# A change to a kernel

A Trainium2 kernel in raw Bass. Each change is traced through the code before it is run; then its result is given, and at the end why.

## The inputs

From the reference program:

~~~python
D_MODEL = 1024
BATCH = 1
SEQ = 512
DEPTH = 2
CHUNK = 64
N_MIXERS = 2
RWKV_HEAD = 64
RWKV_HEADS = D_MODEL // RWKV_HEAD
DECAY_LORA = 64
AAA_LORA = 64
MV_LORA = 32
GATE_LORA = 160
GN_EPS = 64e-5
CONV_WIDTH = 31
FFN_CONV_WIDTH = 3
D_FF = 2816
MEM_TOKENS = 256
XATTN_HEADS = 4
XATTN_HEAD_DIM = D_MODEL // XATTN_HEADS
NORM_EPS = 1e-6
LN_EPS = 1e-5
DEPTH_2 = 1
Q_BLOCK = 128
GLA_HEADS = 4
GLA_DK = 64
GLA_DV = 128
GLA_LOWRANK = 16
GLA_TAU = 16.0
FOX_HEADS = 8
FOX_HD = 64
CONV_W = 3
EPS = 1e-6
GLA_WIDTH = GLA_HEADS * GLA_DV
FOX_WIDTH = FOX_HEADS * FOX_HD
IN_SPLITS = (GLA_HEADS * GLA_DK, GLA_HEADS * GLA_DK, GLA_WIDTH, GLA_WIDTH, GLA_LOWRANK,
             FOX_WIDTH, FOX_WIDTH, FOX_WIDTH, FOX_HEADS, D_MODEL, D_MODEL)
IN_COLS = sum(IN_SPLITS)
IN_OFFSETS = tuple(int(v) for v in np.cumsum(IN_SPLITS)[:-1])
_drawn_inputs = setup_inputs
def setup_inputs(seed=0):
    out = dict(first_inputs(seed))
    for name, value in second_inputs(seed + 1).items():
        if name != "x":
            out[name + "_2"] = value
    return out
def setup_inputs(seed=0):
    import zlib
    import numpy as np
    out = dict(_drawn_inputs(seed))
    spreads = {}
    factors = {'mem_norm_g': 4.211,
     'norm_xattn_g': 6.365,
     'rwkv_w1': 2.908,
     'rwkv_w2': 2.832,
     'rwkv_ln_b': 3.326,
     'conv_b_in': 4.234,
     'conv_ln_b': 4.352,
     'conv_b_out': 2.736,
     'norm_mix_g_2': 3.566,
     'gla_alpha_b_2': 3.462,
     'gla_out_norm_g_2': 8.0,
     'fox_q_norm_g_2': 8.0,
     'fox_k_norm_g_2': 8.0,
     'gate_b_2': 3.801,
     'norm_ffn_g_2': 12.033,
     'conv_b_2': 16.646,
     'norm_final_g_2': 7.821}
    for name, (base, spread) in spreads.items():
        noise = np.random.default_rng([zlib.crc32(name.encode()), seed]).standard_normal(out[name].shape)
        drawn = base * np.exp(spread * noise) if base else spread * noise
        out[name] = __import__('jax').numpy.asarray(drawn.astype(out[name].dtype))
    for name, factor in factors.items():
        out[name] = (out[name] * factor).astype(out[name].dtype)
    return out
~~~

## The kernel

This version passes the check below. Parts that the changes do not touch are left out, as marked.

~~~python
from contextlib import ExitStack
import numpy as np
import concourse.bass as bass
from concourse import mybir
F32 = mybir.dt.float32
F32R = mybir.dt.float32r
ALU = mybir.AluOpType
ACT = mybir.ActivationFunctionType
AX = mybir.AxisListType
P = 128
D = 1024
KT = D // P
T = 512
MEM = 256
# ... lines 15 to 17 left out
SLOTS = 4
CH = 64
NCH = T // CH
CONVW = 31
HALF = 256
# ... lines 23 to 36 left out
UNIT0 = {}
_u = 0
for _name, _n in STREAM:
    UNIT0[_name] = _u
# ... lines 41 to 97 left out
class Chain:
    def __init__(self, eng, sem):
        self.eng, self.sem, self.base, self.n, self.at = eng, sem, 0, 0, None
    def step(self, ins):
        ins.then_inc(self.sem, 1)
        self.n += 1
    def wait(self, back=0):
        v = self.base + self.n - back
        self.eng.wait_ge(self.sem, v if self.at is None else self.at + v)
    def enter(self, i, stride):
        self.base, self.n, self.at = self.base + self.n, 0, i * stride
    def leave(self, rounds, stride):
        assert self.n == stride, (self.n, stride)
        self.base, self.n, self.at = self.base + stride * rounds, 0, None
# ... lines 112 to 118 left out
    def norm(self, stage, split=True):
        n = KT if split else 0
        self.take(stage, sq=KT, rstd=1, split=n, val=n)
    def __call__(self, stage, what):
        return self.first[stage, what]
def build_program(nc, dram):
    plan = Plan()
# ... lines 126 to 132 left out
        plan.take(stage, tile=n)
# ... lines 134 to 172 left out
    with ctx:
# ... lines 174 to 176 left out
        def at(name, shape, dtype, offset):
            assert offset + size(shape) <= nc.sbuf_usable_end, (name, offset)
            return nc.alloc_sbuf_tensor_at(name, shape, dtype, offset=offset)
# ... lines 180 to 183 left out
        def sem(name):
            return ctx.enter_context(nc.semaphore(name))
# ... lines 186 to 191 left out
        acth = place("acth", [P, KT, T], F32R)
        actl = place("actl", [P, KT, T], F32R)
# ... lines 194 to 198 left out
        tmp = place("tmp", [P, 2, T])
        sq_at = cursor[0]
        sq = place("sq", [P, 2, T])
        rstd_at = cursor[0]
        rstd = place("rstd", [P, T])
        zone = cursor[0]
        ident, ones, blk64 = (common[:, j * P:(j + 1) * P] for j in range(3))
        b_eps, b_ln, b_gn, b_rn, b_q, b_eps2 = (eps[:, j:j + 1] for j in range(6))
# ... lines 207 to 209 left out
        def pc(name, k=0):
            c = k + PCOL[name]
            return par[:, c:c + 1] if isinstance(c, int) else par[:, bass.ds(c, 1)]
        cursor[0] = zone
        seqs = place("seqs", [P, 5, 16, 4, CH])
        seq = {n: seqs[:, j] for j, n in enumerate("wakrv")}
        v_at = cursor[0] - 16384
        yx_at = cursor[0]
        mixl = {0: place("mixl", [P, KT, T], F32R), 1: actl, 2: at("mixl_a", [P, KT, T], F32R, zone + 16384)}
        mixh = {0: at("mixh", [P, KT, T], F32R, v_at), 1: acth, 2: at("mixh_w", [P, KT, T], F32R, zone)}
        MIX_TO = {"k": 1, "w": 2, "r": 0, "a": 2, "g": 2, "v": 1}
        bsel = at("bsel", [P, 4, P], F32, rstd_at)
        gmidh = place("gmidh", [P, 2, T], F32R)
        gmidl = place("gmidl", [P, 2, T], F32R)
        mid_at = cursor[0]
        bonus = place("bonus", [8, 2, T])
        midh, midl = at("midh", [P, T], F32R, mid_at), at("midl", [P, T], F32R, mid_at + 2048)
        mid_all, gmid_all = at("mid_all", [P, T], F32, mid_at + 2048), at("gmid_all", [P, 2, T], F32, mid_at - 4096)
        plast = place("plast", [P, 16, 4])
        selk = place("selk", [P, 4, 8])
        kk, cs = (at("prep_" + n, [P, 4, T], F32, xt_at + 8192 * j) for j, n in enumerate(("kk", "cs")))
        pp, pi = (at("prep_" + n, [P, 2, T], F32, yx_at + 4096 * j) for j, n in enumerate(("pp", "pi")))
        pt = at("prep_pt", [P, 2, T], F32, tmp_at)
        room = [[act_at, act_at + 32768], [yx_at, yx_at + 16384], [xt_at, xt_at + 16384], [tmp_at, tmp_at + 10240]]
        def core(name, shape):
            r = next(r for r in room if r[0] + size(shape) <= r[1])
            r[0] += size(shape)
            return at("core_" + name, shape, F32, r[0] - size(shape))
        def both(name, *shape):
            return [core(f"{name}{g}", [P, *shape, CH]) for g in range(2)]
        c_core = place("c_core", [P, 7, CH])
        m_n16, m_a, m_be, ident64 = c_core[:, 0, :], c_core[:, 1:4, :], c_core[:, 4:6, :], c_core[:, 6, :]
        ND, AN0, CC, AT, TF, XX, UU, SS, VS = (both(n, 4) for n in ("nd", "an", "cc", "at", "tf", "x", "u", "s", "vs"))
# ... lines 243 to 251 stand in the diff
        vtok = place("vtok", [P, 2, D])
        delta1 = place("delta1", [P, 2, T])
        smax, snegm, ssum, srec = (place("soft_" + n, [P, 4, 4]) for n in ("max", "negm", "sum", "rec"))
        cursor[0] = zone + 32768
        mem = place("mem", [P, KT, MEM])
        memh = place("memh", [P, KT, MEM], F32R)
        query = place("query", [P, KT, T])
        prob = place("prob", [P, 2, 4, MEM])
        probt = place("probt", [P, 2, 2, T])
        assert cursor[0] == yx_at
        cursor[0] = yx_at + 2048
# ... lines 263 to 265 left out
        headl = at("headl", [P, KT, T], F32R, zone + 32768)
        cursor[0] = zone
# ... lines 268 to 271 left out
        delta2 = at("delta2", [P, 2, T], F32, cu_at)
        acc_y, acc_x = (at("acc_" + n, [P, T], F32, cu_at + 8256 + 2048 * j) for j, n in enumerate("yx"))
        cursor[0] = zone + 49152
# ... lines 275 to 305 left out
        fpt = at("fox_pt", [P, 2, 10 * P], F32, zone + 10240)
        yh, yl = at("yh", [P, KT, T], F32R, zone), at("yl", [P, KT, T], F32R, zone + 16384)
        delta4 = at("delta4", [P, 2, T], F32, zone + 32768)
# ... lines 309 to 312 left out
        bank = [psum[:, i, :] for i in range(8)]
        raw_in = [sem(f"raw_in{i}") for i in range(SLOTS)]
        x_in = [sem(f"x_in{j}") for j in range(4)]
        par_in, common_in, selk_in, ccore_in, cpost_in, xagain_in = (
            sem(n) for n in ("par_in", "common_in", "selk_in", "ccore_in", "cpost_in", "xagain_in"))
        split_hi = sem("split_hi")
        split_done = sem("split_done")
        units_used = sem("units_used")
        tile_full = sem("tile_full")
        evacuated = sem("evacuated")
# ... lines 323 to 325 left out
        val_ready, hi_ready, lo_ready = sem("val_ready"), sem("hi_ready"), sem("lo_ready")
        mid_split = sem("mid_split")
        x_ready = sem("x_ready")
        sum_mm, acc_ready = sem("sum_mm"), sem("acc_ready")
        dve_chain, act_chain = sem("dve_chain"), sem("act_chain")
        bsel_in, kss_ready, rn_ready, bsel_mm, kk_ready = (
            sem(n) for n in ("bsel_in", "kss_ready", "rn_ready", "bsel_mm", "kk_ready"))
        scan_ready, decay_ready = sem("scan_ready"), sem("decay_ready")
# ... lines 334 to 341 stand in the diff
        vt_mm, vt_ready = sem("vt_mm"), sem("vt_ready")
        sc_mm, smax_ready, p_exp, p_ready = sem("sc_mm"), sem("smax_ready"), sem("p_exp"), sem("p_ready")
        pt_mm, pt_v, pt_a = sem("pt_mm"), sem("pt_v"), sem("pt_a")
        conv_ready, gate_ready = sem("conv_ready"), sem("gate_ready")
        diag_ready, tap_mm, tap_ready = sem("diag_ready"), sem("tap_mm"), sem("tap_ready")
        pad_ready, sig_ready, glu_ready, u_ready, mean_mm, uc_ready = (
            sem(n) for n in ("pad_ready", "sig_ready", "glu_ready", "u_ready", "mean_mm", "uc_ready"))
# ... lines 349 to 358 left out
        UC = SLOTS
        SC = 2
        def numbered(names, per=1, first=()):
            done = list(first) + [(what, c + ahead) for c in range(-1, NCH) for what, ahead in names
                                  if 0 <= c + ahead < NCH and (what, c + ahead) != ("S", NCH - 1)]
            return {step: per * (n + 1) for n, step in enumerate(done)}
        IN_AT = numbered((("M2", 1), ("M4", 1), ("M8", 1), ("T4", 1), ("S", 0), ("AM", 1), ("T32", 1), ("KM", 1)), 2)
        X_AT = numbered((("X", 0), ("U", 0), ("N", 2), ("Y", 0), ("TT", 1), ("T32", 1), ("Z", 1), ("T64", 1)), 2, [("N", 0)])
        ACT_AT = numbered((("M2", 1), ("X", 0), ("M4", 1), ("U", 0), ("M8", 1), ("Y", 0), ("TT", 1), ("AM", 1),
                           ("Z", 1), ("KM", 1), ("AN", 2)), 1, [("AN", 0)])
        DVE_AT = numbered((("M4", 1), ("M8", 1), ("T4", 1), ("S", 0), ("CC", 1), ("N", 2), ("T32", 1), ("BE", 1), ("T64", 1)),
# ... lines 370 to 380 left out
        def _(sp):
            for j in range(4):
                sp.dma_start(xt[:, 2 * j:2 * j + 2, 1:T + 1], dram["x"][:, 2 * j:2 * j + 2, :]).then_inc(x_in[j], 16)
            sp.dma_start(common[:, :], dram["c_common"]).then_inc(common_in, 16)
            sp.dma_start(par[:, :], dram["par"]).then_inc(par_in, 16)
            sp.dma_start(selk[:, :, :], dram["c_prep"].rearrange("p (k h) -> p k h", k=4)).then_inc(selk_in, 16)
            sp.dma_start(c_core[:, :, :], dram["c_core"].rearrange("p (k t) -> p k t", t=CH)).then_inc(ccore_in, 16)
            with sp.Fori(0, UNITS // SLOTS) as i:
                for s in range(SLOTS):
                    sp.wait_ge(split_done, i * SLOTS + s + 1)
                    sp.dma_start(raw[:, s, :], dram["weights"][i * SLOTS + s]).then_inc(raw_in[s], 16)
        @block.gpsimd
        def _(pool):
# ... lines 394 to 416 left out
            pool.sem_inc(split_done, UC)
# ... lines 418 to 432 left out
        def _(pe):
# ... lines 434 to 436 left out
            def product(out, slot, b, hi, lo, start, stop, rows=slice(0, P)):
                w_h, w_l = wh[rows, slot, b * P:(b + 1) * P], wl[rows, slot, b * P:(b + 1) * P]
                for w, m, first, last in ((w_h, hi, start, False), (w_h, lo, False, False), (w_l, hi, False, stop)):
                    for n in range(0, out.shape[1], HALF):
                        ins = pe.matmul(out[:, n:n + HALF], w, m[:, n:n + HALF], start=first and n == 0,
                                        stop=last and n + HALF >= out.shape[1])
                return ins
            def split_unit(u):
                pe.wait_ge(split_done, u + 1 + UC)
            def free_bank(t):
                pe.wait_ge(evacuated, t + 1)
            def part(stage, k):
                pe.wait_ge(lo_ready, plan(stage, "split") + k + 1 + SC)
            def dense(stage, source, hi, lo, n=T, units=None, skip=0, also=None):
                u0, t0 = UNIT0[stage] + skip, plan(stage, "tile") + skip
# ... lines 452 to 475 left out
            def down(stage, source, hi, lo):
                u0, t0 = UNIT0[stage], plan(stage, "tile")
# ... lines 478 to 513 left out
            u, t0, f0 = UNIT0["w2a2"], plan("w2a2", "tile"), plan("w2a2", "full")
# ... lines 515 to 624 left out
            def core_round(i, c, n):
# ... lines 626 to 663 left out
                for g in range(2):
                    if n:
                        pe.wait_ge(core_a[g], when(ACT_AT, "M4", i, 1))
                        pe.wait_ge(core_v[g], when(DVE_AT, "M4", i, 1))
# ... lines 668 to 676 left out
                for g in range(2):
                    if n:
                        pe.wait_ge(core_a[g], when(ACT_AT, "M8", i, 1))
                        pe.wait_ge(core_v[g], when(DVE_AT, "M8", i, 1))
# ... lines 681 to 695 left out
                for g in range(2):
                    if c:
                        pe.wait_ge(core_a[g], when(ACT_AT, "Y", i, 0))
                        pe.wait_ge(core_v[g], when(DVE_AT, "S", i, 0))
                    else:
                        pe.wait_ge(core_v[g], when(DVE_AT, "T4", i, 1))
# ... lines 702 to 706 left out
                def keys_free(g):
                    if n > 1:
                        pe.wait_ge(core_v[g], when(DVE_AT, "N", i, 2))
                    else:
                        pe.wait_ge(core_v[g], when(DVE_AT, "CC", i, 1))
# ... lines 712 to 723 left out
                pe.wait_ge(core_v[0], when(DVE_AT, "T32", i, 1))
# ... lines 725 to 730 left out
                pe.wait_ge(core_v[1], when(DVE_AT, "T32", i, 1))
# ... lines 732 to 749 left out
            for g in range(2):
                for q in range(4):
                    core_n(g, q, lambda q: seq["a"][:, 8 * g, q, :], lambda q: seq["w"][:, 8 * g, q, :])
            core_round(-1, 0, 2)
            with pe.Fori(0, NCH - 2) as i:
                core_round(i, 2, 2)
            core_round(NCH - 2, 2, 1)
            core_round(NCH - 1, 2, 0)
# ... lines 758 to 790 stand in the diff
            def values_by_token(l):
                for mt in range(2):
                    for c in range(2):
                        for j in range(4):
                            ins = pe.transpose(bank[4 + 2 * mt + c][:, j * P:(j + 1) * P],
                                               vals[:, 4 * c + j, mt * P:(mt + 1) * P], ident)
                        ins.then_inc(vt_mm, 1)
# ... lines 798 to 804 left out
            def attention(l):
# ... lines 806 to 812 left out
                if l == 0:
                    dense("q0", "norm_x0", acth, actl, units=4)
# ... lines 815 to 830 left out
                for h in range(4):
# ... lines 832 to 846 left out
                    for dt in range(2):
# ... lines 848 to 852 left out
                        ins.then_inc(tile_full, 1)
# ... lines 854 to 899 left out
            def hybrid():
# ... lines 901 to 1041 left out
                u0, t0 = UNIT0["branch"], plan("branch", "tile")
# ... lines 1043 to 1066 left out
        def _(act):
# ... lines 1068 to 1071 left out
            def weight_high(u, i=None, per=SLOTS):
                if isinstance(i, int):
                    u, i = u + i * per, None
                    if u >= UNITS:
                        return
                s = u % SLOTS
                if i is None:
                    act.wait_ge(units_used, u + 1)
                    act.wait_ge(raw_in[s], 16 * (u // SLOTS) + 16)
                else:
                    act.wait_ge(units_used, i * per + (u + 1))
                    act.wait_ge(raw_in[s], i * (16 * (per // SLOTS)) + (16 * (u // SLOTS) + 16))
                    hold()
                act.activation(wh[:, s, :], raw[:, s, :], ACT.Identity).then_inc(split_hi, 1)
# ... lines 1086 to 1115 left out
            def high_part(stage, to, n=T, count=KT):
                g0, v0 = plan(stage, "split"), plan(stage, "val")
# ... lines 1118 to 1123 left out
            def bank_of(t):
                return bank[t % 4]
            def used(stage, j=0):
                act.wait_ge(units_used, UNIT0[stage] + j + 1 + UC)
            def seq_tile(stage, i, name, j):
                used(stage, i)
                act.activation(seq[name][:, 8 * (j // 4):8 * (j // 4) + 8, j % 4, :],
                               bank_of(plan(stage, "tile") + i).rearrange("p (c t) -> p c t", t=CH),
                               ACT.Identity).then_inc(evacuated, 1)
                weight_high(UNIT0[stage] + i + SLOTS)
# ... lines 1134 to 1138 left out
            def deltas(stage, buf, per, bias=None, skip=0, count=8):
                t0, x0 = plan(stage, "tile"), plan(stage, "x") + skip
                with act.Fori(0, count // 4) as i:
                    for s in range(4):
# ... lines 1143 to 1145 left out
                        act.activation(buf[:, s % 2, :], bank_of(t0 + s)[:, :], ACT.Identity,
                                       bias=bias(i * 4 + s) if bias else 0.0).then_inc(evacuated, 1)
                        weight_high(UNIT0[stage] + skip + s + SLOTS, i)
            def deltas_normed(stage, buf, per, norm, gain=None, split=True, bias=None, h=acth):
                t0, x0, sq0 = plan(stage, "tile"), plan(stage, "x"), plan(norm, "sq")
                g0, v0 = (plan(norm, "split"), plan(norm, "val")) if split else (0, 0)
                n = 2 if gain else 1
                def four(i):
                    for s in range(4):
# ... lines 1155 to 1159 left out
                        act.activation(buf[:, s % 2, :], bank_of(t0 + s)[:, :], ACT.Identity,
                                       bias=bias(i * 4 + s) if bias else 0.0).then_inc(evacuated, 1)
                        weight_high(UNIT0[stage] + (s + 1) * per - 1 + SLOTS, i, 4 * per)
                        act.wait_ge(x_ready, i * 4 + (x0 + s + 1 + SC))
                        for j in range(n):
                            act.wait_ge(sq_used, i * (4 * n) + (sq0 + n * s + j + 1))
                            hold()
                            act.activation(sq[:, (n * s + j) % 2, :], x(i * 4 + s), ACT.Square,
                                           scale=pc(gain, i * 4 + s) if j else 1.0).then_inc(sq_ready, 1)
# ... lines 1169 to 1226 left out
            t0, f0 = plan("w2a2", "tile"), plan("w2a2", "full")
            for j in range(KT):
                act.wait_ge(tile_full, f0 + 2 * j + 2)
                for h, (to, bias) in enumerate((("w", "w0"), ("a", "a0"))):
                    act.activation(seq[to][:, 8 * (j // 4):8 * (j // 4) + 8, j % 4, :],
                                   bank_of(t0 + 2 * j + h).rearrange("p (c t) -> p c t", t=CH),
                                   ACT.Sigmoid, bias=pc(bias, j)).then_inc(evacuated, 1)
            weight_high(UNIT0["w2a2"] + SLOTS)
            for s in range(4):
                for j in (2 * s, 2 * s + 1):
                    act.wait_ge(sq_used, plan("knorm", "sq") + j + 1)
                    act.activation(sq[:, j % 2, :].rearrange("p (c t) -> p c t", t=CH),
                                   seq["k"][:, 8 * (j // 4):8 * (j // 4) + 8, j % 4, :], ACT.Square,
                                   scale=pc("k_k", j)).then_inc(sq_ready, 1)
# ... lines 1241 to 1244 left out
            chain.wait()
            act.activation(bonus[0:8, :, :], bonus[0:8, :, :], ACT.Exp, bias=eps[0:8, 3:4], scale=-0.5).then_inc(rn_ready, 1)
            for s in range(5, 8):
                seq_tile("r", s, "r", s)
            for p in range(4):
                if p:
                    act.wait_ge(prep_done, p + 1)
                for j in (2 * p, 2 * p + 1):
# ... lines 1253 to 1256 left out
                    act.activation(w_, w_, ACT.Exp, scale=-RSQRT_E).then_inc(decay_ready, 1)
                for j in (2 * p, 2 * p + 1):
                    seq_tile("v", j, "v", j)
            def core_evac(g, to, b, c0, c1):
                src = psum.rearrange("p b t -> p (b t)")[:, (4 * g + b) * T + c0:(4 * g + b) * T + c1]
                act.activation(to, src.rearrange("p (j t) -> p j t", t=CH), ACT.Identity).then_inc(core_a[g], 1)
            def wide(buf):
                return buf.rearrange("p m q t -> p (m q) t")
            def core_copies(i, c, n):
# ... lines 1266 to 1272 left out
                for g in range(2):
                    if n:
# ... lines 1275 to 1277 left out
                        act.wait_ge(core_v[g], when(DVE_AT, "M4", i, 1))
# ... lines 1279 to 1286 left out
                if c:
                    for g in range(2):
                        act.wait_ge(core_x[g], when(X_AT, "Y", i, 0))
                        core_evac(g, seq["r"][:, i + 8 * g, :, :], 2, 0, 256)
                if not n:
                    return
                for g in range(2):
                    act.wait_ge(core_x[g], when(X_AT, "TT", i, 1))
                    core_evac(g, wide(TBZ[g][:, 1:3]), 1, 0, 512)
                    act.wait_ge(core_v[g], when(DVE_AT, "CC", i, 1))
                    core_evac(g, AT[g][:, :, :], 2, 256, 512)
                for g in range(2):
# ... lines 1299 to 1301 left out
                    act.activation(KTV[g].rearrange("p j (b q) t -> p b j (q t)", b=2),
                                   psum[:, 4 * g + 2:4 * g + 4, 256:512].rearrange("p b (j t) -> p b j t", j=2),
                                   ACT.Identity).then_inc(core_a[g], 1)
                    if n > 1:
                        next_blocks(g, i, 2)
            def next_blocks(g, i, ahead):
                act.wait_ge(core_v[g], when(DVE_AT, "N", i, ahead))
                act.activation(wide(AN[g]), wide(AN_NEXT[g]), ACT.Identity).then_inc(core_a[g], 1)
            for g in range(2):
                next_blocks(g, -1, 1)
            core_copies(-1, 0, 2)
# ... lines 1313 to 1355 stand in the diff
                high_part("norm_mem0", memh, MEM)
            deltas("o", delta0, 1, count=4)
            act.wait_ge(mem_in, 16)
            memory_norm()
            deltas("o", delta0, 1, skip=4, count=4)
            def evac(stage, to, func=ACT.Identity, n=T, count=None, skip=0, bias=None):
                u0, t0 = UNIT0[stage] + skip, plan(stage, "tile") + skip
                with act.Fori(0, (count or dict(STREAM)[stage]) // 4) as i:
                    for s in range(4):
                        act.wait_ge(units_used, i * 4 + (u0 + s + 1 + UC))
                        hold()
                        act.activation(to(i * 4 + skip + s), bank_of(t0 + s)[:, 0:n], func).then_inc(evacuated, 1)
                        weight_high(u0 + s + SLOTS, i)
            def stream_norm(l):
# ... lines 1370 to 1375 left out
                high_part(stage, acth)
            def values_by_token(l):
                for j in range(4):
                    act.wait_ge(vt_mm, 4 * l + j + 1)
                    act.activation(vtok[:, j // 2, (j % 2) * T:(j % 2 + 1) * T], bank[4 + j],
                                   ACT.Identity).then_inc(vt_ready, 1)
            def memory_side():
# ... lines 1383 to 1385 left out
                act.wait_ge(lo_ready, plan("norm_mem0", "split") + KT + SC)
                for part, kept in enumerate((memh, meml)):
                    act.dma_start(dram["memn"][part], kept[:, :, :].bitcast(F32)).then_inc(mem_out, 16)
                evac("kv0", lambda k: vals[:, k - 8, :], n=MEM, count=8, skip=8)
                values_by_token(0)
            def attention(l):
                def exps(h):
                    act.wait_ge(smax_ready, 4 * l + h + 1)
                    for tt in range(4):
                        ins = act.activation(prob[:, h % 2, tt, :],
                                             bank[4 + tt // 2][:, (tt % 2) * MEM:(tt % 2 + 1) * MEM], ACT.Exp,
                                             bias=snegm[:, h, tt:tt + 1], scale=1.0 / 16,
# ... lines 1398 to 1411 left out
                for h in range(4):
                    act.wait_ge(pt_mm, 4 * l + h + 1)
                    act.activation(probt[:, h % 2, 1, :], bank[7], ACT.Identity).then_inc(pt_a, 1)
                    if h < 2:
                        exps(h + 2)
                    for j in range(2 * h, 2 * h + 2):
                        t = plan(f"heads{l}", "tile") + j
                        act.wait_ge(tile_full, plan(f"heads{l}", "full") + j + 1)
                        act.wait_ge(lo_ready, g0 + j + 1)
                        act.activation(tmp[:, (g0 + j) % 2, :], bank_of(t), ACT.Identity).then_inc(evacuated, 1)
                        act.wait_ge(evacuated, t + 1 + UC)
                        act.activation(headh[:, j, :], tmp[:, (g0 + j) % 2, :], ACT.Identity).then_inc(hi_ready, 1)
                deltas_normed(f"xo{l}", delta1, 1, f"norm_ffn{l}")
            def ffn(l):
                total_rms(f"norm_ffn{l}")
                up, c0 = f"up{l}", plan(f"up{l}", "conv")
                g0, v0 = plan(up, "split"), plan(up, "val")
                per = 2 if l < 2 else 1
                with act.Fori(0, FT // 2) as i:
# ... lines 1431 to 1436 left out
                    for s in range(2):
                        act.wait_ge(val_ready, i * 2 + (v0 + s + 1))
                        hold()
                        act.activation(hidh[:, i * 2 + s, :], tmp[:, (g0 + s) % 2, :],
                                       ACT.Identity).then_inc(hi_ready, 1)
# ... lines 1442 to 1445 left out
            def convolution():
                act.wait_ge(x_ready, plan("down0", "x") + KT + SC)
# ... lines 1448 to 1451 left out
                def gates(k):
# ... lines 1453 to 1455 left out
                    act.activation(glu[:, k, :], glu[:, k, :], ACT.Sigmoid,
                                   bias=pc("conv_b_in", k + KT)).then_inc(sig_ready, 1)
                def diagonals(k0):
                    for k in (k0, k0 + 1):
                        if k >= 4:
                            act.wait_ge(tap_mm, k - 3)
                        for j in range(PETAPS):
                            ins = act.activation(diag[k % 2][:, j, :], ident, ACT.Identity,
                                                 scale=pc("conv_dw", k * CONVW + j))
# ... lines 1465 to 1517 left out
            def hybrid():
# ... lines 1519 to 1565 left out
                def fox_rms(j):
# ... lines 1567 to 1571 left out
                    for s in range(2):
                        chain.wait(1 - s)
                        act.activation(frs[:, s, :], frs[:, s, :], ACT.Exp, bias=b_q if j < 4 else 0.0,
                                       scale=-0.5).then_inc(frs_ready, 1)
# ... lines 1576 to 1612 left out
                def fox_exps(h):
# ... lines 1614 to 1616 left out
                    for qt in range(4):
                        b, o = ((4, 0), (4, P), (5, 0), (6, 0))[qt]
                        n = (qt + 1) * P
                        ins = act.activation(fp[:, h % 2, FOX_OFF[qt]:FOX_OFF[qt] + n], bank[b][:, o:o + n], ACT.Exp,
                                             bias=fneg[:, h, qt:qt + 1], accum_out=fsum[:, h, qt:qt + 1])
# ... lines 1622 to 1643 left out
                g0, v0 = plan("branch", "split"), plan("branch", "val")
# ... lines 1645 to 1667 left out
        def _(dve):
# ... lines 1669 to 1673 left out
            mul, add, sub = ALU.mult, ALU.add, ALU.subtract
            def bank_of(t):
                return bank[t % 4]
            def lows(stage, h, l, i, n=T):
                g = plan(stage, "split")
                for s in range(2):
                    dve.wait_ge(hi_ready, i * 2 + (g + s + 1))
                    dve.tensor_tensor(l[:, i * 2 + s, 0:n], tmp[:, (g + s) % 2, 0:n],
                                      h[:, i * 2 + s, 0:n].bitcast(F32), sub).then_inc(lo_ready, 1)
# ... lines 1683 to 1767 left out
            def seq_tile(name, half, q):
                return seq[name][:, 8 * half:8 * half + 8, q, :]
            def chunks(ap):
                return ap.rearrange("p (c t) -> p c t", t=CH)
            def cumulate(k):
                half, q = divmod(k, 4)
# ... lines 1774 to 1829 left out
            dve.tensor_copy(bonus[0:8, :, :], psum[0:8, 6:8, :]).then_inc(prep_done, 1)
# ... lines 1831 to 1843 left out
            def core_first(g, back):
                chain.wait(back)
                dve.tensor_tensor(T1M[g][:, 0, :, :], ND[g][:, :, :], every(ident64), add).then_inc(core_v[g], 1)
            def core_add(g, b, half, to, other):
                dve.tensor_tensor(to, quarter(bank[4 * g + b], half), other, add).then_inc(core_v[g], 1)
            def core_state(g, i):
# ... lines 1850 to 1853 left out
                chain.wait()
                dve.tensor_tensor(s_, s_, keep, mul).then_inc(core_v[g], 1)
            def core_sums(i, c, n):
# ... lines 1857 to 1865 left out
                def outputs_mask(g):
                    dve.wait_ge(core_in[g], when(IN_AT, "AM", i, 1))
                    dve.tensor_tensor(CC[g][:, :, :], quarter(bank[4 * g + 2], 0), every(m_be[:, 1, :]),
                                      mul).then_inc(core_v[g], 1)
                def merged(g):
# ... lines 1871 to 1873 left out
                    dve.tensor_tensor(TBZ[g][:, 1, :, :], quarter(bank[4 * g + 1], 1), TBZ[g][:, 1, :, :],
                                      add).then_inc(core_v[g], 1)
# ... lines 1876 to 1902 left out
                for g in range(2):
                    dve.wait_ge(core_a[g], when(ACT_AT, "KM", i, 1))
                    for j in range(2):
                        ins = dve.tensor_tensor(
                            BE[g][:, j, :, :].rearrange("p (b q) t -> p b q t", b=2),
                            psum[:, 4 * g + 2:4 * g + 4, j * P:(j + 1) * P].rearrange("p b (q t) -> p b q t", t=CH),
                            m_be[:, j, :].rearrange("p (b q t) -> p b q t", b=1, q=1).to_broadcast([P, 2, 2, CH]), mul)
                    ins.then_inc(core_v[g], 1)
                    dve.wait_ge(core_x[g], when(X_AT, "T64", i, 1))
# ... lines 1912 to 1915 left out
                core_between(g, 0)
                core_between(g, 1)
                core_first(g, 0)
            core_sums(-1, 0, 2)
            with dve.Fori(0, NCH - 2) as i:
                chain.enter(i, 4)
# ... lines 1922 to 1950 stand in the diff
                normed("norm_mem0", lambda k: mem[:, k, :], lambda k: pc("mem_norm_g", k), memh, meml, MEM)
            residual("o", delta0, count=4)
            memory_norm()
            residual("o", delta0, skip=4, count=4)
            def attention(l):
                if l == 0:
                    normed("norm_x0", x, lambda k: pc("norm_xattn_g", k))
                else:
                    dve.wait_ge(rstd_ready, plan("norm_x1", "rstd") + 1)
                def queries(j0, j1):
                    for j in range(j0, j1):
                        dve.wait_ge(units_used, UNIT0["q1"] + j + 1 + UC)
                        dve.tensor_tensor(query[:, j, :], bank_of(plan("q1", "tile") + j), rstd[:, :],
                                          mul).then_inc(evacuated, 1)
                def soft_max(h):
                    dve.wait_ge(sc_mm, 4 * l + h + 1)
                    chain.step(dve.tensor_reduce(smax[:, h, :], psum[:, 4:6, :].rearrange(
                        "p b (a m) -> p (b a) m", m=MEM), AX.X, ALU.max))
                    chain.wait()
                    dve.tensor_scalar(snegm[:, h, :], smax[:, h, :], -1.0 / 16, None, mul).then_inc(smax_ready, 1)
                def head_lows(h):
                    for j in range(2 * h, 2 * h + 2):
                        dve.wait_ge(hi_ready, g0 + j + 1)
                        dve.tensor_tensor(headl[:, j, :], tmp[:, (g0 + j) % 2, :], headh[:, j, :].bitcast(F32),
                                          sub).then_inc(lo_ready, 1)
# ... lines 1976 to 1984 left out
                for h in range(4):
# ... lines 1986 to 1988 left out
                    chain.wait()
# ... lines 1990 to 2000 left out
            def ffn(l):
                dve.memset(cu[:, :, 0:2], 0.0).then_inc(pad_ready, 1)
                dve.wait_ge(pad_ready, l + 1)
                t0, u0, c0 = plan(f"up{l}", "tile"), UNIT0[f"up{l}"], plan(f"up{l}", "conv")
                g0, v0 = plan(f"up{l}", "split"), plan(f"up{l}", "val")
                dve.wait_ge(rstd_ready, plan(f"norm_ffn{l}", "rstd") + 1)
                def scaled(i, s):
                    dve.wait_ge(units_used, i * 4 + (u0 + s + 1 + UC))
                    if l < 2 or s % 2 == 0:
                        dve.wait_ge(conv_ready, i * 4 + (c0 + s + 1) if l < 2 else i * 2 + (c0 + s // 2 + 1 + UC - 2))
                    else:
                        dve.wait_ge(val_ready, i * 2 + (v0 - 1 + s // 2))
                    dve.tensor_tensor(cu[:, s, 2:T + 2], bank_of(t0 + s), rstd[:, :], mul).then_inc(evacuated, 1)
# ... lines 2014 to 2016 left out
                with dve.Fori(0, FT // 2) as i:
# ... lines 2018 to 2024 left out
                    for s in range(4):
                        col = (i * 2 + s // 2) * 3 + ((s % 2) * FT * 3 + l * 2 * FT * 3)
                        to = (cv if s % 2 else cg)[:, s // 2, :]
                        chain.wait(3)
                        chain.step(dve.scalar_tensor_tensor(out=to, in0=cu[:, s, 1:T + 1], scalar=pc("ffn_dw", col + 1),
                                                            in1=to, op0=mul, op1=add))
                    for s in range(4):
                        col = (i * 2 + s // 2) * 3 + ((s % 2) * FT * 3 + l * 2 * FT * 3)
                        to = (cv if s % 2 else cg)[:, s // 2, :]
                        chain.wait(3 - s)
                        dve.scalar_tensor_tensor(out=to, in0=cu[:, s, 0:T], scalar=pc("ffn_dw", col),
                                                 in1=to, op0=mul, op1=add).then_inc(conv_ready, 1)
                    for s in range(2):
                        dve.wait_ge(gate_ready, i * 2 + (c0 // 2 + s + 1))
                        dve.wait_ge(conv_ready, i * 4 + (c0 + 2 * s + 2 + UC))
                        dve.wait_ge(lo_ready, i * 2 + (g0 + s + 1))
                        dve.tensor_tensor(tmp[:, (g0 + s) % 2, :], sg[:, s, :], cv[:, s, :], mul).then_inc(val_ready, 1)
# ... lines 2042 to 2155 left out
            def hybrid():
                t0, u0 = plan("in2", "tile"), UNIT0["in2"]
# ... lines 2158 to 2278 left out
                t0, u0, f0 = plan("branch", "tile"), UNIT0["branch"], plan("branch", "full")
# ... lines 2280 to 2292 left out
            def ffn2(scaled):
                t0, v0, g0 = plan("up2", "tile"), plan("up2", "val"), plan("up2", "split")
# ... lines 2295 to 2350 left out
def pack(i):
# ... lines 2352 to 2354 left out
    g2 = padded(g("rwkv_g2")[0], 2 * P, D)
# ... lines 2356 to 2411 left out
def kernel(**inputs):
# ... lines 2413 to 2416 left out
    dram = {n[3:]: nc.dram_tensor(n, a.shape, F32, kind="ExternalInput").ap() for n, a in arrays.items()}
    dram["out"] = nc.dram_tensor("out_x", (P, KT, T), F32, kind="ExternalOutput").ap()
    dram["memn"] = nc.dram_tensor("memn", (2, P, KT, MEM), F32, kind="Internal").ap()
# ... lines 2420 to 2423 left out
~~~

## The check

Each version is built for the chip and then run in the instruction-level simulator with its race detector on. The run must end, and the outputs must be finite and agree with the reference within bounds. A version can fail by a data race, a semaphore race, a deadlock, NaN or inf, wrong values, a read of memory that it has not written, or a refusal by the build. The simulator fills memory that was never written with NaN and refuses most reads of bytes that still belong to an earlier tile.

## Change 1, to the kernel above

~~~diff
--- before.py
+++ after.py
@@ -243,9 +243,9 @@
         T1M, TBZ, WRE = both("t1m", 3, 4), both("tbz", 3, 4), both("wre", 4, 3)
         AN_NEXT, AN, BE, KTV, WA, WR, AK = (both(n, 2, 4) for n in ("an_next", "an12", "be", "ktv", "wa", "wr", "ak"))
         c_post = at("c_post", [P, 5, P], F32, yx_at)
-        grs = at("grs", [P, KT, T], F32, zone)
         delta0 = at("delta0", [P, 2, T], F32, yx_at + 10240)
-        g_all = at("g_all", [P, KT, T], F32, zone + 16384)
+        bselr = at("bselr", [8, 4, P], F32R, yx_at + 14336)
+        bonus_h, bonus_l = (at("bonus_" + n, [8, 2, T], F32R, zone + 8192 + 4096 * j) for j, n in enumerate("hl"))
         cursor[0] = zone
         keys = place("keys", [P, KT, MEM])
         vals = place("vals", [P, KT, MEM])
@@ -334,8 +334,8 @@
         bonus_mm = sem("bonus_mm")
         prep_done = sem("prep_done")
         core_in, core_x, core_v, core_a, core_s = ([sem(f"core_{e}{g}") for g in range(2)] for e in ("in", "x", "v", "a", "s"))
-        mean_pe, var_pe, post_v, post_sq, post_ln, post_a = (
-            sem(n) for n in ("mean_pe", "var_pe", "post_v", "post_sq", "post_ln", "post_a"))
+        mean_pe, var_pe, post_v, post_sq, post_dev, post_y, bonus_pe, bonus_split = (
+            sem(n) for n in ("mean_pe", "var_pe", "post_v", "post_sq", "post_dev", "post_y", "bonus_pe", "bonus_split"))
         act_held, pe_held = sem("act_held"), sem("pe_held")
         out_in = sem("out_in")
         mem_in, mem_out, mem_back = sem("mem_in"), sem("mem_out"), sem("mem_back")
@@ -758,33 +758,37 @@
             for g in range(2):
                 pe.wait_ge(core_v[g], DVE_AT["T64", NCH - 1])
                 pe.wait_ge(core_a[g], ACT_AT["Y", NCH - 1])
-            for j in range(KT):
-                u, t = UNIT0["g2"] + j // 4, plan("g2", "tile") + j
-                pe.wait_ge(mid_split, 3)
-                if j % 4 == 0:
-                    split_unit(u)
-                free_bank(t)
-                for b in range(2):
-                    mm_ = product(bank[t % 4][:, :], u % SLOTS, 2 * (j % 4) + b, gmidh[:, b, :], gmidl[:, b, :],
-                                  b == 0, b == 1)
-                mm_.then_inc(units_used if j % 4 == 3 else tile_full, 1)
             pe.wait_ge(cpost_in, 16)
-            pe.wait_ge(evacuated, plan("g2", "tile") + 8 + UC)
-            for k in range(KT + 2):
+            pe.wait_ge(mid_split, 3)
+            for k in range(KT + 1):
                 if k < KT:
                     half, q = divmod(k, 4)
-                    if k >= 2:
-                        pe.wait_ge(post_v, k - 1)
-                    pe.matmul(bank[k % 2][:, :], c_post[:, 4, :], seq["r"][:, 8 * half:8 * half + 8, q, :], start=True, stop=True)
-                    pe.matmul(bank[6 + k % 2][:, :], c_post[0:8, q, :], bonus[0:8, half, :],
-                              start=True, stop=True).then_inc(mean_pe, 1)
-                if k >= 2:
-                    n = k - 2
+                    if k:
+                        pe.wait_ge(post_y, k)
+                    pe.matmul(bank[4], c_post[:, 4, :], seq["r"][:, 8 * half:8 * half + 8, q, :], start=True,
+                              stop=True).then_inc(mean_pe, 1)
+                    u, t = UNIT0["g2"] + k // 4, plan("g2", "tile") + k
+                    if k % 4 == 0:
+                        split_unit(u)
+                    free_bank(t)
+                    for b in range(2):
+                        mm_ = product(bank[t % 4][:, :], u % SLOTS, 2 * (k % 4) + b, gmidh[:, b, :], gmidl[:, b, :],
+                                      b == 0, b == 1)
+                    mm_.then_inc(units_used if k % 4 == 3 else tile_full, 1)
+                if k:
+                    n = k - 1
                     pe.wait_ge(post_sq, n + 1)
-                    if n >= 4:
-                        pe.wait_ge(post_ln, n - 3)
-                    pe.matmul(bank[2 + n % 4][:, :], blk64, sq[:, n % 2, :], start=True, stop=True).then_inc(var_pe, 1)
-            pe.wait_ge(post_ln, KT)
+                    pe.wait_ge(post_v, n + 1)
+                    pe.matmul(bank[5 + n % 3], blk64, sq[:, n % 2, :], start=True, stop=True).then_inc(var_pe, 1)
+                if k < KT:
+                    pe.wait_ge(bonus_split, 3)
+                    if k >= 3:
+                        pe.wait_ge(lo_ready, plan("post", "split") + k - 2 + SC)
+                    for m, part_ in enumerate((bonus_h, bonus_l)):
+                        for n in range(0, T, HALF):
+                            ins = pe.matmul(bank[5 + k % 3][:, n:n + HALF], bselr[:, q, :], part_[:, half, n:n + HALF],
+                                            start=m == 0 and n == 0, stop=m == 1 and n > 0)
+                    ins.then_inc(bonus_pe, 1)
             dense("o", "post", acth, actl, units=4)
             norm_sum("norm_mem0", MEM)
             dense("o", "post", acth, actl, units=4, skip=4)
@@ -1313,43 +1317,36 @@
             with act.Fori(0, NCH - 2) as i:
                 core_copies(i, 2, 2)
             core_copies(NCH - 2, 2, 1)
+            for g in range(2):
+                act.wait_ge(core_v[g], DVE_AT["T64", NCH - 1])
+            act.dma_start(c_post[:, :, :], dram["c_post"].rearrange("p (k m) -> p k m", k=5)).then_inc(cpost_in, 16)
             core_copies(NCH - 1, 2, 0)
             for g in range(2):
-                act.wait_ge(core_v[g], DVE_AT["T64", NCH - 1])
                 act.wait_ge(core_a[g], ACT_AT["Y", NCH - 1])
+            act.wait_ge(cpost_in, 16)
+            act.activation(bselr[:, :, :], c_post[0:8, 0:4, :], ACT.Identity).then_inc(bonus_split, 1)
+            act.activation(bonus_h[:, :, :], bonus[0:8, :, :], ACT.Identity).then_inc(bonus_split, 1)
             act.dma_start(xt[:, :, 1:T + 1], dram["x"]).then_inc(xagain_in, 16)
             act.dma_start(mem[:, :, :], dram["mem"]).then_inc(mem_in, 16)
-            act.dma_start(c_post[:, :, :], dram["c_post"].rearrange("p (k m) -> p k m", k=5)).then_inc(cpost_in, 16)
-            for j in range(KT):
-                if j % 4 == 3:
-                    act.wait_ge(units_used, UNIT0["g2"] + j // 4 + 1 + UC)
-                else:
-                    act.wait_ge(tile_full, plan("g2", "full") + 1 + 3 * (j // 4) + j % 4)
-                act.activation(g_all[:, j, :], bank_of(plan("g2", "tile") + j)[:, :],
-                               ACT.Identity).then_inc(evacuated, 1)
-                if j % 4 == 3:
-                    weight_high(UNIT0["g2"] + j // 4 + SLOTS)
             g0, v0 = plan("post", "split"), plan("post", "val")
-            def post_ln_(k):
-                act.wait_ge(var_pe, k + 1)
-                act.activation(grs[:, k, :], bank[2 + k % 4][:, :], ACT.Ln, bias=b_gn, scale=1.0 / CH).then_inc(post_ln, 1)
-            for k in range(KT):
-                half, q = divmod(k, 4)
-                act.wait_ge(post_v, k + 1)
+            for k in range(KT + 2):
+                if k < KT:
+                    half, q = divmod(k, 4)
+                    act.wait_ge(mean_pe, k + 1)
+                    if k >= 2:
+                        act.wait_ge(var_pe, k - 1)
+                    act.activation(sq[:, k % 2, :], bank[4], ACT.Square).then_inc(post_sq, 1)
+                    act.activation(seq["r"][:, 8 * half:8 * half + 8, q, :], bank[4].rearrange("p (c t) -> p c t", t=CH),
+                                   ACT.Identity, scale=pc("ln_g", k)).then_inc(post_y, 1)
+                if 1 <= k <= KT:
+                    act.wait_ge(var_pe, k)
+                    v_ = bank[5 + (k - 1) % 3]
+                    act.activation(v_, v_, ACT.Sqrt, bias=b_gn, scale=1.0 / CH).then_inc(post_dev, 1)
                 if k >= 2:
-                    act.wait_ge(var_pe, k - 1)
-                act.activation(sq[:, k % 2, :].rearrange("p (c t) -> p c t", t=CH),
-                               seq["r"][:, 8 * half:8 * half + 8, q, :], ACT.Square).then_inc(post_sq, 1)
-                if k >= 2:
-                    post_ln_(k - 2)
-            post_ln_(KT - 2)
-            post_ln_(KT - 1)
-            for k in range(KT):
-                act.wait_ge(post_ln, k + 1)
-                act.activation(grs[:, k, :], grs[:, k, :], ACT.Exp, scale=-0.5).then_inc(post_a, 1)
-            for k in range(KT):
-                act.wait_ge(val_ready, v0 + k + 1)
-                act.activation(acth[:, k, :], tmp[:, (g0 + k) % 2, :], ACT.Identity).then_inc(hi_ready, 1)
+                    act.wait_ge(val_ready, v0 + k - 1)
+                    act.activation(acth[:, k - 2, :], bank[5 + (k - 2) % 3], ACT.Identity).then_inc(hi_ready, 1)
+                if k in (4, KT):
+                    weight_high(UNIT0["g2"] + k // 4 - 1 + SLOTS)
             def memory_norm():
                 square("norm_mem0", lambda k: mem[:, k, :], MEM)
                 rsqrt("norm_mem0", b_eps, MEM)
@@ -1922,29 +1919,38 @@
                 core_sums(i, 2, 2)
                 chain.leave(NCH - 2, 4)
             core_sums(NCH - 2, 2, 1)
-            for k in range(KT):
-                y_, v_ = (seq_tile(n, k // 4, k % 4) for n in "rv")
-                dve.wait_ge(mean_pe, k + 1)
-                dve.tensor_copy(y_, chunks(bank[k % 2]))
-                dve.tensor_tensor(v_, chunks(bank[6 + k % 2]), v_, mul).then_inc(post_v, 1)
-            dve.wait_ge(evacuated, plan("g2", "tile") + 8 + UC)
-            dve.wait_ge(post_v, KT)
-            for k in range(0, KT, 2):
-                y_, v_ = ([seq_tile(n, k // 4, (k + s) % 4) for s in range(2)] for n in "rv")
-                for s in range(2):
-                    dve.wait_ge(post_a, k + s + 1)
-                    chain.step(dve.scalar_tensor_tensor(out=y_[s], in0=y_[s], scalar=pc("ln_g", k + s),
-                                                        in1=chunks(grs[:, k + s, :]), op0=mul, op1=mul))
-                for s in range(2):
-                    chain.wait(1)
-                    chain.step(dve.scalar_tensor_tensor(out=y_[s], in0=y_[s], scalar=pc("ln_b", k + s),
-                                                        in1=v_[s], op0=add, op1=add))
-                for s in range(2):
-                    chain.wait(1 - s)
-                    dve.wait_ge(lo_ready, plan("post", "split") + k + s + 1)
-                    dve.tensor_tensor(chunks(tmp[:, (plan("post", "split") + s) % 2, :]), y_[s],
-                                      chunks(g_all[:, k + s, :]), mul).then_inc(val_ready, 1)
-                lows("post", acth, actl, k // 2)
+            dve.wait_ge(bonus_split, 2)
+            dve.tensor_tensor(bonus_l[:, :, :], bonus[0:8, :, :], bonus_h[:, :, :].bitcast(F32), sub).then_inc(bonus_split, 1)
+            g0, u0, f0 = plan("post", "split"), UNIT0["g2"], plan("g2", "full")
+            for k in range(KT + 2):
+                if k < KT:
+                    v_ = seq_tile("v", k // 4, k % 4)
+                    dve.wait_ge(bonus_pe, k + 1)
+                    dve.tensor_tensor(v_, chunks(bank[5 + k % 3]), v_, mul).then_inc(post_v, 1)
+                if 1 <= k <= KT:
+                    n = k - 1
+                    z_ = bank[5 + n % 3]
+                    y_, v_ = (seq_tile(m, n // 4, n % 4) for m in "rv")
+                    dve.wait_ge(post_dev, n + 1)
+                    chain.step(dve.reciprocal(z_, z_))
+                    dve.wait_ge(post_y, n + 1)
+                    chain.wait()
+                    chain.step(dve.tensor_tensor(chunks(z_), chunks(z_), y_, mul))
+                    dve.wait_ge(post_v, n + 1)
+                    chain.wait()
+                    chain.step(dve.tensor_tensor(v_, chunks(z_), v_, add))
+                    if n % 4 == 3:
+                        dve.wait_ge(units_used, u0 + n // 4 + 1 + UC)
+                    else:
+                        dve.wait_ge(tile_full, f0 + 1 + 3 * (n // 4) + n % 4)
+                    chain.wait()
+                    dve.scalar_tensor_tensor(out=chunks(z_), in0=v_, scalar=pc("ln_b", n),
+                                             in1=chunks(bank_of(plan("g2", "tile") + n)), op0=add, op1=mul).then_inc(val_ready, 1)
+                if k >= 2:
+                    dve.wait_ge(hi_ready, g0 + k - 1)
+                    dve.tensor_tensor(actl[:, k - 2, :], bank[5 + (k - 2) % 3], acth[:, k - 2, :].bitcast(F32),
+                                      sub).then_inc(lo_ready, 1)
+                    dve.sem_inc(evacuated, 1)
             dve.wait_ge(xagain_in, 16)
             def memory_norm():
                 dve.wait_ge(mem_in, 16)
~~~

### Trace

1. The hunks, in order.
- Allocation: `grs` and `g_all` go. `bselr` [8,4,P] F32R appears at yx_at+14336, and `bonus_h`/`bonus_l` [8,2,T] F32R at zone+8192 and zone+12288.
- Semaphores: `post_ln` and `post_a` go. `post_dev`, `post_y`, `bonus_pe` and `bonus_split` come.
- PE: the g2 tiles (banks t%4), mean (bank 4), bonus and variance (banks 5..7) are merged in one loop of 9 trips.
- ACT: the c_post DMA moves before `core_copies(NCH - 1, 2, 0)`. Two split copies and a 10-trip loop replace g_all, Ln and Exp.
- DVE: `bonus_l`, then a 10-trip loop working in PSUM, with `dve.sem_inc(evacuated, 1)`.

2. Bytes. `seqs` puts w at zone, a at +16384, k at +32768, r at +49152, v at +65536, and yx_at is zone+81920. `bonus_h` and `bonus_l` cover w rows 8..15 on partitions 0..7. Are those still read by the core? ACT writes `bonus_h` after `core_a[g] >= ACT_AT["Y", NCH - 1]` for both groups. Each Y copy waited for PE's last Y, and the Trainium skill's tensor page says matmuls complete in program order. DVE writes `bonus_l` after `bonus_split` 2, behind the same waits. `vals` reuses the bytes only with kv0, which PE reaches after this loop. No conflict here.

3. `bselr` ends at yx_at+16384 and starts where `delta0` (10240 + 4096) ends; c_post takes 0..2560. Running the core allocator: nine pairs of 1024 bytes give 18432, T1M reaches 24576, TBZ 30720. WRE[0] (3072) no longer fits in 32768 and lands at yx_at..+3072; WRE[1] follows; AN_NEXT[0] fills the act room; AN_NEXT[1], AN and BE take yx_at+6144..+16384. So `bselr` lies on BE[1], written after the Y waits: closed.

4. c_post lies on WRE[0]. Its DMA now waits only for `core_v[g] >= DVE_AT["T64", NCH - 1]`, before the last round's X, U and Y. Does round NCH-1 read WRE[0]? The PE lines and most writers are left out. What is printed is that T64 of the last chunk is DVE's last core step (`core_sums(NCH - 2, 2, 1)` is the last call), so any PE operand of the inverse is finished with. A WRE read in Y would be a race; no printed line shows one. This stays open as a risk.

5. Can the early ACT wait hang? T64 of chunk 7 needs ACT work of `core_copies(NCH - 2, 2, 1)`, issued before it, and PE's round NCH-2. Nothing printed makes it need the last round. It ends.

6. First trips. PE k=0: mean 0 to bank 4, g2 tile 0, then `bonus_split` 3 (ACT twice, DVE once, itself after 2), bonus 0 to bank 5. DVE k=0 makes v·bonus, post_v 1. ACT k=0 does Square and Identity from bank 4, post_sq 1, post_y 1. PE k=1: post_y 1, mean 1, g2 tile 1, post_sq 1 and post_v 1, variance 0 over bank 5, bonus 1 to bank 6. ACT k=1: mean_pe 2, then var_pe 1, Sqrt, post_dev 1. DVE k=1: bonus_pe 2, post_dev 1, reciprocal, multiply, add, tile_full f0+1, val_ready v0+1. ACT k=2 waits v0+1 and writes acth 0. DVE k=2 waits g0+1 and writes actl 0.

7. Middle trip, PE k=3. Bonus 3 goes to bank 5 after `lo_ready` plan+1+SC, item 0's low part. That comes at DVE k=2, which also needs bonus_pe 3 and post_dev 2; both need only PE k=2. PE k=4 calls `free_bank` for g2 tile 4, needing one DVE `evacuated`, given at DVE k=2. DVE k=4 waits `units_used` u0+1+UC for n=3, from PE k=3. ACT k=4 calls weight_high for UNIT0+4, needing UNIT0+5, the same value. No cycle.

8. Last trips. PE k=8 does variance 7 after post_sq 8 and post_v 8. ACT k=8: var_pe 8, post_dev 8, val_ready v0+7, weight_high for unit 1 (used at PE k=7). ACT k=9 takes v0+8; DVE k=9 takes g0+8. The printed loop gives eight each of val, hi, lo and evacuated. tile_full gets 6, and `f0 + 1 + 3 * (n // 4) + n % 4` gives f0+1..3, f0+4..6.

9. PSUM conflicts. Bank 4: PE mean k waits post_y k; ACT's Square precedes that Identity in the ACT queue, which the Trainium skill's tensor page calls strict FIFO. Banks 5..7: DVE reads the bonus (post_v), PE overwrites, ACT takes Sqrt (post_dev), DVE works to val_ready, ACT reads (hi_ready), DVE reads (lo_ready), and PE reuses the bank. Each handover has its wait. The first writes come after T64 and Y of both groups. `sq[k % 2]` is rewritten after var_pe k-1, the reader of item k-2.

10. Operands. The Trainium skill's PSUM page allows one PSUM tensor input per VectorE instruction: z with y in SBUF; z with v; v with the g2 bank; z with acth. Each has one, and PSUM outputs are fp32. The in-place chain calls `chain.wait()` before every reuse of z or v, so no same-engine read is stale. The new F32R operands are written as F32R by ACT or DVE. The bonus start flag falls once per bank; the second half's cleared bits make it overwrite, and part l then accumulates.

11. Values. Bank 4 takes the place of the old centred y, and the old copy to y is gone. ACT stores y·ln_g after mean_pe has read that tile. The result is (y·ln_g/sqrt(var/64+eps) + v·bonus + ln_b)·g, the former formula. Sqrt measures 58 ULP on [1,2), in the Trainium skill's ScalarE page, followed by a reciprocal; small. A selector of zeros and ones with a high/low bonus keeps the sum accurate.

12. `dve.sem_inc(evacuated, 1)` hangs on no engine instruction, and the Trainium skill's PSUM page warns that such an increment is no completion signal. Does it release the g2 bank early? Item n's read carries val_ready; ACT waits for it, and DVE waits `hi_ready` for that item before the increment. The read is done.

13. Could ACT's first `evacuated` for stage o mix with DVE's eighth? The first o tile needs all eight low parts. The last of those is signalled by the instruction before the eighth sem_inc, so that increment has no printed edge to ACT's. The wait for o tile 3 needs all eight g2 evacuations. If `dense` frees its four banks before finishing a tile, only DVE can meet it; if tile by tile, the count could mix. The `dense` body is left out, so this stays a risk.

14. After the loop, bank 4's last read is covered: DVE waited post_y 8 before the low part that PE needs for o. The xt and mem DMAs still follow the Y waits.

15. Weighing: every printed handover, count and operand closes. The two open places are the c_post DMA over WRE[0], a possible race, and the last `sem_inc`. The riskiest access with a printed closure is the bonus overwrite of banks 5..7, closed by `pe.wait_ge(lo_ready, plan("post", "split") + k - 2 + SC)`. The forecast is that the version passes, with a data race at c_post as the main alternative.

Verdict before the run: it passes the check (chance of passing: 66 in 100).

### Result

The version failed with a semaphore race.

~~~text
SemaphoreRace: PE (I-4027) waits for semaphore $118 evacuated >= 56, which can be met by DVE (I-18023) (incremented it to 56) and also by Activation (I-14205) (incremented it to 57), Activation (I-14212) (incremented it to 58): on hardware the wait may pass after either.
~~~

## Trying a fix

Step 13 found it: `evacuated` 56 is DVE's eighth `dve.sem_inc(evacuated, 1)`, awaited by PE for o tile 3; Activation's 57 and 58 evacuate o tiles 0 and 1. A repair can order Activation's first o increment after 56, and a wait in Activation's queue does so directly.

~~~diff
--- before.py
+++ after.py
@@ -1348,4 +1348,5 @@
                 if k in (4, KT):
                     weight_high(UNIT0["g2"] + k // 4 - 1 + SLOTS)
+            act.wait_ge(evacuated, plan("g2", "tile") + 8 + UC)
             def memory_norm():
                 square("norm_mem0", lambda k: mem[:, k, :], MEM)
~~~

The target, plan("g2", "tile") + 8 + UC, is 56 if the reported wait is o tile 3's. Activation's increments then follow the counted ones. No cycle arises: DVE's eighth increment needs only `hi_ready` values that Activation gave before. The remaining risks are a data race of the early c_post DMA over WRE[0], left open in step 4, and wrong values, which the first message could have hidden; neither has printed evidence. Chance of passing: 85 in 100.

The patched version passed the check.

The run confirms that the wait in Activation's queue orders the counts; the patched version was not run on a chip. It cures the fault: Activation now waits for DVE's eighth increment before stage `o`. The body of `dense` and the numbers of the plan are left out, so that the reported wait is the one for o tile 3 is inferred from the counts in the message. By the same rule, putting the removed PE wait back before `dense("o", ...)` should also do; that was not run. "needs only `hi_ready` values" is false: DVE's trips also wait for `bonus_pe`, `post_dev`, `units_used` and `tile_full`. They leave no cycle.

## Why change 1 failed

The rule comes from the tools: an increment that a wait did not count is safe when it is ordered after the wait, or after the increments that the wait counted. Before the change Activation made the g2 and the `o` increments in one queue, and PE waited for all eight g2 evacuations before it went on. After it DVE makes the g2 increments, and nothing orders Activation's 57 and 58 after DVE's 56 or after PE's wait for 56.

On a chip the early pass looks harmless (not run). Bank 3's last g2 read precedes `val_ready`, `hi_ready` and `lo_ready`, so the bank is already free. A late increment can only delay the later waits.

The trace in hindsight. Step 13 found the exact pair and even the wait, "The wait for o tile 3 needs all eight g2 evacuations", then left it as a risk; step 15 forecast a pass and ranked the `c_post` DMA above it. The assumption never tested was that PE might claim all four banks before ACT evacuates any. The printed ACT side points the other way: `deltas` evacuates one bank per `s` and calls `weight_high(UNIT0[stage] + skip + s + SLOTS, i)` after each, so tiles are handed over one unit at a time. The change also removed `pe.wait_ge(evacuated, plan("g2", "tile") + 8 + UC)`, and step 1 did not list that removed wait. Step 12 answered only whether the bank was read, which is right, but not whether the count was ordered. The `c_post` risk of step 4 did not show: the check reported no race in the patched version, which keeps the early DMA. The lines that would settle it by reading are left out.

To carry over. When a semaphore's increments move to another engine for one stage, check each wait that counts the last of them: a later increment by another engine is safe when it is ordered after that wait, or after the increments that it counts. A signal that shows a data read finished does not order a `sem_inc` placed after that signal.
